# A change to a kernel

A Trainium2 kernel in raw Bass. Each change is traced through the code before it is run; then its result is given, and at the end why.

## The inputs

From the reference program:

~~~python
D_MODEL = 1024
BATCH = 1
SEQ = 256
DEPTH = 1
GRID_W = 64
CTX_LEN = 256
EPS = 1e-6
GLA_HEADS = 4
GLA_DK = 64
GLA_DV = 128
GLA_QK = GLA_HEADS * GLA_DK
GLA_V = GLA_HEADS * GLA_DV
GLA_RANK = 16
GLA_GATE_NORM = 16.0
GLA_CHUNK = 16
SSD_HEADDIM = 64
SSD_INNER = 512
SSD_HEADS = SSD_INNER // SSD_HEADDIM
SSD_GROUPS = 2
SSD_HEADS_PER_GROUP = SSD_HEADS // SSD_GROUPS
SSD_STATE = 128
SSD_CHUNK = 128
SSD_CONV_DIM = SSD_INNER + 2 * SSD_GROUPS * SSD_STATE
SSD_CONV_K = 3
MIX_WIDTH = GLA_V + SSD_INNER
IN_SPLITS = (GLA_QK, GLA_QK, GLA_V, GLA_V, GLA_RANK, SSD_INNER, SSD_CONV_DIM, SSD_HEADS)
IN_DIM = sum(IN_SPLITS)
IN_OFFSETS = tuple(int(o) for o in np.cumsum(IN_SPLITS)[:-1])
N_EXPERTS = 32
TOP_K = 4
D_FF = 1024
SWIGLU_LIMIT = 7.0
SWIGLU_ALPHA = 1.702
MOE_BLOCK = 256
kernel_name = "hybrid_gla_ssd_moe_prefix_dit"
~~~

The reference program's inputs, by name, type and shape:

~~~text
x: float32 [1, 256, 1024]
c: float32 [1, 1024]
ctx: float32 [1, 256, 1024]
c_ctx: float32 [1024]
w_mod: float32 [1, 1024, 6144]
b_mod: float32 [1, 6144]
norm1: float32 [1, 1024]
w_in: float32 [1, 1024, 3096]
gla_w_gk_up: float32 [1, 2, 16, 256]
gla_b_gk: float32 [1, 2, 256]
gla_norm: float32 [1, 128]
ssd_conv_w: float32 [1, 3, 3, 1024]
ssd_conv_b: float32 [1, 1024]
ssd_dt_bias: float32 [1, 2, 8]
ssd_A_log: float32 [1, 2, 8]
ssd_D: float32 [1, 8]
ssd_norm: float32 [1, 512]
w_out: float32 [1, 1024, 1024]
norm2: float32 [1, 1024]
w_router: float32 [1, 1024, 32]
b_router: float32 [1, 32]
w_gate_up: float32 [1, 32, 1024, 2048]
b_gate_up: float32 [1, 32, 2048]
w_down: float32 [1, 32, 1024, 1024]
b_down: float32 [1, 32, 1024]
final_norm: float32 [1024]
~~~

## The kernel

This version passes the check below. Parts that the changes do not touch are left out, as marked.

~~~python
from contextlib import ExitStack
import concourse.bass as bass
from concourse import mybir
F32 = mybir.dt.float32
I32 = mybir.dt.int32
ALU = mybir.AluOpType
ACT = mybir.ActivationFunctionType
AX = mybir.AxisListType
P = 128
D = 1024
KC = D // P
T = 256
TX = 256
NT = T // P
EPS = 1e-6
GH, DK, DV = 4, 64, 128
RANK = 16
GATE_NORM = 16.0
BLK = 64
NB = T // BLK
NPT = P // BLK
KNEAR, KV = NPT * P, NPT * (P + T)
CLAMP = 40.0
SH, HP, SG, NS = 8, 64, 2, 128
HPG = SH // SG
SI = SH * HP
GRID = 64
ROWS = T // GRID
NE = 32
FF = 1024
SLOTS = 64
NJ = NE + 15
FEW = 4
LIMIT, ALPHA = 7.0, 1.702
UNIT = 2048
N_SMALL = 11
NSLOT = 12
FSLOT = 10
N_MOD1, N_IN, N_MOD2, N_OUT = 8, 12, 16, 4
N_FRONT = N_MOD1 + N_IN + N_MOD2 + N_OUT
SPAN = 384
def bc(ap, shape):
    return ap.to_broadcast(shape)
def job_tables(nc, v, S, step, total, nblk, incl, job_no, w, JE, JQ, ints, ones):
    V = nc.vector
    TT, TS, STT = V.tensor_tensor, V.tensor_scalar, V.scalar_tensor_tensor
# ... lines 47 to 50 left out
        step(STT(out=nblk, in0=total, scalar=b * SLOTS + 0.5, in1=nblk, op0=ALU.is_gt, op1=ALU.add))
# ... lines 52 to 55 left out
    row = lambda ap: bc(ap.rearrange("p (a e) -> p a e", a=1), [P, n, NE])
# ... lines 57 to 71 left out
def layer_kernel(nc, A, out):
    with ExitStack() as ctx:
        def sb(name, cols, parts=P, dt=F32):
            return ctx.enter_context(nc.sbuf_tensor(name, [parts, cols], dt))[:]
        def sem(name):
            return ctx.enter_context(nc.semaphore(name))
        ring = sb("ring", NSLOT * UNIT)
        bank = [ctx.enter_context(nc.psum_tensor(f"bank{i}", [P, 512], F32))[:] for i in range(8)]
        def slot(i):
            return ring[:, i * UNIT:(i + 1) * UNIT]
# ... lines 82 to 107 left out
        gB = sb("gB", 4 * 2 * 257 + 2 * 1536)
# ... lines 109 to 124 left out
        kxT = sb("kxT", 256)
        gS = sb("gS", 256).rearrange("p (d v) -> p d v", d=2)
        sS = sb("sS", 1024).rearrange("p (d c) -> p d c", d=2)
        mask = [sb(f"mask{d}", SPAN) for d in range(2)]
        upper, ones, lower = mask[0][:, 0:P], mask[0][:, P:2 * P], mask[1][:, 0:P]
# ... lines 130 to 132 left out
        cs = sb("cs", KC * 32).rearrange("p (k c) -> p k c", k=KC)
        c_in = sb("c_in", KC * 2).rearrange("p (k c) -> p k c", k=KC)
        modrow = sb("modrow", 1024).rearrange("p (r c) -> p r c", r=2)
# ... lines 136 to 159 left out
        RT, GT = (qv[1][:, i * 2 * (NE + 1):(i + 1) * 2 * (NE + 1)].rearrange("p (t j) -> p t j", t=2) for i in range(2))
        JE, JQ = kx[0][:, 0:NJ + 1], kx[0][:, P:P + NJ + 1]
# ... lines 162 to 168 left out
        SGT = fB[:, 2432:2688].rearrange("p (t c) -> p t c", t=2)
# ... lines 170 to 177 left out
        slot_q = cB[:, 0:2 * T]
        job_no = cB[:, 2 * T:2 * T + NJ + 1]
        loaded = [sem(f"slot{i}_loaded") for i in range(NSLOT)]
        names = """norm_in ones_ready modc_ready hl_ready hx_ready dtT_ready dtt_done gla_sq ssd_sq log_done rank_done mod1_used mod2_used cT_in xT_in small_in late_in consts zeroed cs_ready row1_ready
        sq_ready sq_summed sum_done rinv_ready rstd_ready xh_ready h_ready
        fm_done fm_evac gate_done gate_read soft_arg soft_ready
        tm_done tm_evac misc_filled misc_read conv_ready conv_act
        dt_ready dt_exp dt_sp kvarg_ready exp_ready kvmul_ready
        score_done pt_ready o_done o_copied
        sn_in eac_ready negA_ready rb_done arg_ready segexp_ready segm_ready segm_used ydiag_done
        row2_ready rows_ready silu_ready gst sst gsq ssq mix_ready ex_ready ex_done h2_ready yz_ready sel_made xw_ready seg0
        op_done op_read xnew_ready nsq nst
        s_ready sg_ready sgt_ready sel_ready gather_done xg_ready gu_done gm_ready sig_ready
        act_ready actT_done actT_ready sel_used y_ready sgt_done scat_done moe_used moe_done up_read
        job_tables slots_ready fsq fst out_ready stored dve act pool mr""".split()
        S = {n: sem(n) for n in names}
        class Steps:
            def __init__(self, eng, sm):
                self.eng, self.sm, self.n = eng, sm, 0
            def __call__(self, ins):
                self.n += 1
                ins.then_inc(self.sm, 1)
            def settle(self):
                self.eng.wait_ge(self.sm, self.n)
        MISC = (bank[2], bank[7])
        M_MODT, M_CB, M_B = 0, 1, 3
        M_ACOL = 4
        M_GLA = 5
        M_X = 13
        X_ORDER = (2, 3, 0, 1)
        M_ST = 17
        M_YOFF = 19
        M_ROWS = (23, 24, 25, 26, 29, 30, 31, 32)
        M_MIXT = (27, 28, 33, 34)
        M_H2T = 35
        def in_item_bank(i):
            return bank[3 + i % 2]
        def op_bank(r):
            return bank[(3, 4, 1, 0)[r]]
        def rb_bank(i):
            return bank[(3, 4, 1)[i % 3]]
        FM = [("gk", 0, True)] + [("xbc", m, m < 6) for m in range(8)] + [("k", 0, True), ("k", 1, True),
                                                                       ("q", 0, False), ("q", 1, False)]
        TM = [("dt", 0, 0), ("v", 0, 0), ("v", 0, 1), ("v", 1, 0), ("v", 1, 1),
              ("g", 0, 0), ("g", 1, 0), ("z", 0, 0), ("z", 1, 0)]
        U_IN = N_MOD1
        U_MOD2 = U_IN + N_IN
        U_OUT = U_MOD2 + N_MOD2
        def consumed(u):
            if u < U_IN:
                return S["mod1_used"], u + 1
            if u < U_IN + 6:
                return S["fm_done"], 2 * (u - U_IN) + 3
            if u < U_MOD2:
                return S["tm_done"], (3, 5, 6, 7, 8, 9)[u - U_IN - 6]
            if u < U_OUT:
                return S["mod2_used"], u - U_MOD2 + 1
            return S["op_done"], 4 if u < U_OUT + 2 else 8
        def front_slot(u):
            return slot(u % FSLOT)
        def await_unit(eng, u):
            eng.wait_ge(loaded[u % FSLOT], 16 * (u // FSLOT + 1))
        GU = A["w_gate_up"].rearrange("e (k p) f -> e k p f", p=P)
        DN = A["w_down"].rearrange("e (i k p) f -> e i p k f", p=P, k=2)
        block = ctx.enter_context(nc.Block())
        @block.sync
        def _(sp):
            sp.dma_start(c_in, A["c2"].rearrange("k p c -> p k c")).then_inc(S["cT_in"], 16)
            def front_unit(u):
                if u >= FSLOT:
# ... lines 248 to 265 left out
            def expert_unit(i, gate_up, down):
                dst = slot(i)
                if i < KC:
                    sp.dma_start(dst, gate_up[i]).then_inc(loaded[i], 16)
                else:
                    sp.dma_start(dst.rearrange("p (k n) -> p k n", k=2), down[i - KC]).then_inc(loaded[i], 16)
# ... lines 272 to 277 left out
            def dyn(e):
                return (GU[bass.ds(e, 1)].rearrange("e k p f -> (e k) p f"),
                        DN[bass.ds(e, 1)].rearrange("e i p k f -> (e i) p k f"))
# ... lines 281 to 292 left out
        def _(pool):
# ... lines 294 to 301 left out
            assert len(small) == N_SMALL
            nc.gpsimd.memset(cs, 0.0).then_inc(S["zeroed"], 1)
            nc.gpsimd.memset(mask[0], 1.0).then_inc(S["ones_ready"], 1)
            pool.dma_start(bmodT, A["bmodT"]).then_inc(S["norm_in"], 16)
            pool.dma_start(n1T, A["n1T"]).then_inc(S["norm_in"], 16)
            pool.wait_ge(S["ones_ready"], 1)
            step(nc.gpsimd.memset(mask[1], 1.0))
            step(nc.gpsimd.memset(ident, 0.0))
            step(nc.gpsimd.memset(modrow, 0.0))
            step(nc.gpsimd.iota(
                slot_no.rearrange("p (a s) -> p a s", a=2), [[0, 2], [1, SLOTS]], base=0, channel_multiplier=0,
                allow_small_or_imprecise_dtypes=True))
# ... lines 314 to 327 left out
            step.settle()
            nc.gpsimd.memset(stat, 0.0).then_inc(S["consts"], 1)
            for dst, src in small:
                pool.dma_start(dst, src).then_inc(S["small_in"], 16)
            for g in range(4):
                pool.dma_start(modrow[32 * g:32 * g + 1], A["b_mod2"][:, g:g + 1, :].rearrange("r g c -> g r c")
                               ).then_inc(S["mr"], 16)
            pool.wait_ge(S["misc_filled"], M_MODT + 1)
            pool.dma_start(snrow, A["ssd_norm"].partition_broadcast(P)).then_inc(S["sn_in"], 16)
            pool.wait_ge(S["kvmul_ready"], 4)
            pool.wait_ge(S["o_done"], 2)
            pool.dma_start(wr, A["w_router"].rearrange("(k p) e -> p k e", p=P)).then_inc(S["late_in"], 16)
            pool.dma_start(n2row, A["norm2"].partition_broadcast(P)).then_inc(S["late_in"], 16)
            pool.dma_start(fnrow, A["final_norm"].partition_broadcast(P)).then_inc(S["late_in"], 16)
            pool.wait_ge(S["ydiag_done"], SH)
            pool.wait_ge(S["segm_ready"], 2 * SH)
            pool.dma_start(x_tm, A["x"].rearrange("(t p) c -> p t c", p=P)).then_inc(S["late_in"], 16)
            pool.dma_start(brows, A["b_moe"]).then_inc(S["late_in"], 16)
            pool.wait_ge(S["op_done"], 8)
            nc.gpsimd.iota(job_no, [[1, NJ + 1]], base=0, channel_multiplier=0,
                           allow_small_or_imprecise_dtypes=True).then_inc(S["slots_ready"], 1)
            nc.gpsimd.iota(slot_q.rearrange("p (q a s) -> p q a s", a=2, s=SLOTS), [[SLOTS, T // SLOTS], [0, 2], [1, SLOTS]],
                           base=0, channel_multiplier=0, allow_small_or_imprecise_dtypes=True).then_inc(S["slots_ready"], 1)
        @block.scalar
        def _(sc):
            step = Steps(sc, S["act"])
            A_ = nc.scalar.activation
# ... lines 355 to 380 left out
            def conv_silu(m):
                n = T + TX if m < 6 else T
                sc.wait_ge(S["conv_ready"], m + 1)
                A_(conv[:, m, 0:n], conv[:, m, 0:n], ACT.Silu).then_inc(S["conv_act"], 1)
# ... lines 385 to 394 left out
            def tm_evac(i):
                kind, half, c = TM[i]
                b = in_item_bank(len(FM) + i)
                sc.wait_ge(S["tm_done"], i + 1)
                if kind == "dt":
                    A_(dtr, b[:, 0:4 * SH].rearrange("p (t h) -> p t h", t=4), ACT.Copy).then_inc(S["tm_evac"], 1)
                    return
                col = {"v": 0, "g": 512, "z": 1024}[kind] + 256 * half
                dst = (vx if c else vgz)[:, :, col:col + 256]
                A_(dst, b.rearrange("p (t c) -> p t c", t=2), ACT.Copy).then_inc(S["tm_evac"], 1)
# ... lines 405 to 411 left out
            def decay_exps(n):
                d = n % 2
                b = n % 2
                up = 1.0 / GATE_NORM
                sc.wait_ge(S["kvarg_ready"], n + 1)
                sgn = -1.0 if d == 0 else 1.0
                A_(kv[n], kv[n], ACT.Exp, scale=sgn * up).then_inc(S["exp_ready"], 1)
                A_(qv[b], qv[b], ACT.Exp, scale=-sgn * up).then_inc(S["exp_ready"], 1)
                if d == 0:
                    A_(qd[n], pre[:, n, 0, 1:T + 1], ACT.Exp, scale=up).then_inc(S["exp_ready"], 1)
                    A_(kx[b], pre[:, n, 1, 1:TX + 1], ACT.Exp, scale=-up,
                       bias=stat[:, 16 + n:17 + n]).then_inc(S["exp_ready"], 1)
                else:
                    A_(qd[n], pre[:, n, 0, 0:T], ACT.Exp, scale=-up,
                       bias=stat[:, 16 + n:17 + n]).then_inc(S["exp_ready"], 1)
                    A_(kx[b], pre[:, n, 1, 0:TX], ACT.Exp, scale=up).then_inc(S["exp_ready"], 1)
            def o_copy(c):
                sc.wait_ge(S["o_done"], c + 1)
                ov_ = o_sb.rearrange("p (t h v) -> p t h v", t=2, h=GH)
                for e in range(2):
                    src = bank[5 + e].rearrange("p (t c v) -> p t c v", t=2, c=2)[:, :, c, :]
                    A_(ov_[:, :, 2 * c + e, :], src, ACT.Copy).then_inc(S["o_copied"], 1)
# ... lines 434 to 444 left out
            decay_exps(3)
            tm_evac(7)
            tm_evac(8)
            sc.wait_ge(S["misc_filled"], M_X + 4)
            o_copy(0)
            o_copy(1)
            sc.wait_ge(S["tm_evac"], len(TM))
            gz = vgz[:, :, 512:1536]
            A_(gz, gz, ACT.Silu).then_inc(S["silu_ready"], 1)
            sc.wait_ge(S["o_copied"], 4)
            for a in range(8):
                last = A_(sqout[:, a * DV:(a + 1) * DV], o_sb[:, a * DV:(a + 1) * DV], ACT.Square,
                          accum_out=stat[:, a:a + 1])
            last.then_inc(S["gla_sq"], 1)
            sc.wait_ge(S["gst"], 1)
            A_(stat[:, 0:8], stat[:, 0:8], ACT.Sqrt).then_inc(S["gsq"], 1)
            def mod_row(i):
                sc.wait_ge(S["misc_filled"], M_ROWS[i] + 1)
                sc.wait_ge(S["misc_read"], M_ROWS[i])
                A_(gB[:, 512 * i:512 * (i + 1)], MISC[M_ROWS[i] % 2], ACT.Identity,
                   bias=1.0 if i in (4, 5) else 0.0).then_inc(S["misc_read"], 1)
            def mix_t(half, t):
                m = M_MIXT[2 * half + t]
                sc.wait_ge(S["misc_filled"], m + 1)
                sc.wait_ge(S["misc_read"], m)
                A_(mixT[:, 4 * half:4 * half + 4, t * P:(t + 1) * P],
                   MISC[m % 2].rearrange("p (q c) -> p q c", q=4), ACT.Copy).then_inc(S["misc_read"], 1)
            for i in range(2 * SH):
                sc.wait_ge(S["arg_ready"], i + 1)
                A_(seg[i % 4], seg[i % 4], ACT.Exp).then_inc(S["segexp_ready"], 1)
                if i in (12, 14):
                    mod_row(i - 12)
                    mod_row(i - 11)
            mix_t(0, 0)
            mix_t(0, 1)
            for t in range(2):
                sc.wait_ge(S["yz_ready"], t + 1)
                for g in range(SG):
                    last = A_(sqout[:, 512 * t + 256 * g:512 * t + 256 * (g + 1)], y_acc[:, 512 * t + 256 * g:512 * t + 256 * (g + 1)],
                              ACT.Square, accum_out=stat[:, 8 + 2 * t + g:9 + 2 * t + g])
            last.then_inc(S["ssd_sq"], 1)
            sc.wait_ge(S["sst"], 1)
            A_(stat[:, 8:12], stat[:, 8:12], ACT.Sqrt).then_inc(S["ssq"], 1)
            for i in range(4, 8):
                mod_row(i)
            mix_t(1, 0)
            mix_t(1, 1)
            def h2_t(t):
                for half in range(2):
                    m = M_H2T + 2 * t + half
                    sc.wait_ge(S["misc_filled"], m + 1)
                    sc.wait_ge(S["misc_read"], m)
                    A_(h2T[:, 4 * half:4 * half + 4, t * P:(t + 1) * P],
                       MISC[m % 2].rearrange("p (q c) -> p q c", q=4), ACT.Copy).then_inc(S["misc_read"], 1)
            for t in range(NT):
                for half in range(2):
# ... lines 501 to 511 left out
            def job(j):
                sc.wait_ge(S["gm_ready"], j + 1)
                A_(sig, gm, ACT.Sigmoid, scale=ALPHA).then_inc(S["sig_ready"], 1)
# ... lines 515 to 533 left out
        def _(pe):
            mm = nc.tensor.matmul
            def misc_begin(i):
                if i >= 2:
                    pe.wait_ge(S["misc_read"], i - 1)
                return MISC[i % 2]
            def mod_unit(u, dst, k, used):
                await_unit(pe, u)
                w = front_slot(u)
                for g in range(4):
                    last = mm(dst[32 * g:32 * g + 32, :], cs[:, k, :], w[:, 512 * g:512 * (g + 1)],
                              start=(k == 0), stop=(k == KC - 1))
                last.then_inc(used, 1)
# ... lines 547 to 580 left out
            def fm_unit(a):
                fm_chunk(a)
                fm_chunk(a + 1)
# ... lines 584 to 594 left out
            def tm_item(i):
                kind, half, c = TM[i]
                n = len(FM) + i
                b = in_item_bank(n)
                if i == 0:
                    pe.wait_ge(S["fm_evac"], n - 1)
                elif i == 1:
                    pe.wait_ge(S["fm_evac"], n - 1)
                else:
                    pe.wait_ge(S["tm_evac"], i - 1)
                if kind == "dt":
                    pe.wait_ge(S["dtT_ready"], 1)
                    for t in range(4):
                        last = nc.tensor.transpose(b[:, SH * t:SH * (t + 1)], dt_fm[:, t * P:(t + 1) * P],
                                                   ident[64:64 + SH, 64:64 + SH])
                    last.then_inc(S["tm_done"], 1)
                    return
                u = U_IN + 6 + {"v": 0, "g": 2, "z": 4}[kind] + half
                await_unit(pe, u)
                w = front_slot(u).rearrange("p (k c) -> p k c", k=KC)
                for t in range(2):
                    for k in range(KC):
                        last = mm(b[:, 256 * t:256 * (t + 1)], hT[:, k, (2 * c + t) * P:(2 * c + t + 1) * P], w[:, k, :],
                                  start=(k == 0), stop=(k == KC - 1))
                last.then_inc(S["tm_done"], 1)
            def acol_sums():
                b = misc_begin(M_ACOL)
                pe.wait_ge(S["dt_exp"], 1)
                for d in range(2):
# ... lines 624 to 631 left out
                    for t in range(2):
# ... lines 633 to 635 left out
                        if both:
                            last = mm(dst, ones, a_tm[:, 3 - t, d, :], start=False, stop=True)
                last.then_inc(S["misc_filled"], 1)
            for i in range(3):
                tm_item(i)
            pe.wait_ge(S["conv_act"], 8)
            for g in range(SG):
                b = misc_begin(M_CB + g)
                for jt in range(2):
                    last = mm(b[:, 256 * jt:256 * (jt + 1)], conv[:, 4 + g, jt * P:(jt + 1) * P], conv[:, 6 + g, 0:T],
                              start=True, stop=True)
                last.then_inc(S["misc_filled"], 1)
            b = misc_begin(M_B)
            for t in range(2):
                for g in range(SG):
                    last = nc.tensor.transpose(b[:, (2 * t + g) * P:(2 * t + g + 1) * P],
                                               conv[:, 4 + g, (2 + t) * P:(3 + t) * P], ident)
            last.then_inc(S["misc_filled"], 1)
            def gla_scores(n):
                c, d = divmod(n, 2)
                kb, qb = kv[n], qv[n % 2]
                pe.wait_ge(S["kvmul_ready"], n + 1)
                for e in range(2):
                    rows = slice(64 * e, 64 * e + 64)
                    b = bank[e]
                    if n >= 1:
                        pe.wait_ge(S["pt_ready"], 2 * (n - 1) + e + 1)
                    elif e == 0:
                        pe.wait_ge(S["row1_ready"], 1)
                    else:
                        pe.wait_ge(S["rinv_ready"], 1)
                    for blk in range(NB):
                        near = (blk < NPT) == (d == 0)
                        i4 = blk % NPT
                        q = qb[rows, blk * BLK:(blk + 1) * BLK]
                        if near:
                            col = (0 if d == 0 else 2 * P) + i4 * BLK
                            last = mm(b[:, col:col + BLK], kb[rows, i4 * P:(i4 + 1) * P], q, start=True, stop=True)
                        else:
                            for jt in range(2):
                                col = (1 + jt if d == 0 else jt) * P + i4 * BLK
                                last = mm(b[:, col:col + BLK],
                                          kb[rows, KNEAR + T * i4 + P * jt:KNEAR + T * i4 + P * (jt + 1)], q,
                                          start=True, stop=True)
                    last.then_inc(S["score_done"], 1)
                b = misc_begin(M_GLA + 2 * n)
                for t in range(2):
                    last = nc.tensor.transpose(b[:, t * P:(t + 1) * P], kx[n % 2][:, t * P:(t + 1) * P], ident)
                last.then_inc(S["misc_filled"], 1)
                b = misc_begin(M_GLA + 2 * n + 1)
                pe.wait_ge(S["misc_read"], M_GLA + 2 * n + 1)
                pe.wait_ge(S["tm_evac"], 5)
                for e in range(2):
                    h = 2 * c + e
                    for t in range(2):
                        last = mm(b[64 * e:64 * e + 64, 0:DV], kxT[:, t * P + 64 * e:t * P + 64 * e + 64],
                                  vx[:, t, h * DV:(h + 1) * DV], start=(t == 0), stop=(t == 1))
                last.then_inc(S["misc_filled"], 1)
            def gla_out(c):
                pe.wait_ge(S["pt_ready"], 4 * (c + 1))
                pe.wait_ge(S["misc_read"], M_GLA + 4 * (c + 1))
                if c == 0:
                    pe.wait_ge(S["gate_read"], 4)
                for e in range(2):
                    h = 2 * c + e
                    rows = slice(64 * e, 64 * e + 64)
                    for t in range(2):
                        dst = bank[5 + e][:, (2 * t + c) * DV:(2 * t + c + 1) * DV]
                        terms = [(0, 0, 0), (1, 0, 0), (1, 1, 1)] if t == 0 else [(0, 0, 1), (0, 1, 2), (1, 1, 2)]
                        for x, (d, jt, s) in enumerate(terms):
                            mm(dst, pt[:, d, e, s * P:(s + 1) * P], vgz[:, jt, h * DV:(h + 1) * DV],
                               start=(x == 0), stop=False)
                        for d in range(2):
                            last = mm(dst, qd[2 * c + d][rows, t * P:(t + 1) * P], gS[rows, d, :], start=False, stop=(d == 1))
                last.then_inc(S["o_done"], 1)
            def x_t(i):
                b = misc_begin(M_X + i)
                t = X_ORDER[i]
                for m in range(4):
                    last = nc.tensor.transpose(b[:, m * P:(m + 1) * P], conv[:, m, t * P:(t + 1) * P], ident)
                last.then_inc(S["misc_filled"], 1)
            acol_sums()
            tm_item(3)
# ... lines 719 to 724 left out
            tm_item(7)
            gla_scores(2)
            tm_item(8)
            gla_scores(3)
            x_t(0)
            x_t(1)
            gla_out(1)
            x_t(2)
            x_t(3)
            for d in range(2):
                b = misc_begin(M_ST + d)
                pe.wait_ge(S["xw_ready"], d + 1)
                for g in range(SG):
                    for t in range(2):
                        last = mm(b[:, 256 * g:256 * (g + 1)], b_tm[:, t, g, :], xw[:, t, d, 256 * g:256 * (g + 1)],
                                  start=(t == 0), stop=(t == 1))
                last.then_inc(S["misc_filled"], 1)
            pe.wait_ge(S["pt_ready"], 8)
            for m in range(4):
                mod_unit(U_MOD2 + m, bank[0], m, S["mod2_used"])
            for t in range(2):
                for d in range(2):
                    b = misc_begin(M_YOFF + 2 * t + d)
                    pe.wait_ge(S["misc_read"], M_ST + d + 1)
                    for g in range(SG):
                        last = mm(b[:, 256 * g:256 * (g + 1)], conv[:, 6 + g, t * P:(t + 1) * P],
                                  sS[:, d, 256 * g:256 * (g + 1)], start=True, stop=True)
                    last.then_inc(S["misc_filled"], 1)
            def row_sums(i):
                h, d = divmod(i, 2)
                b = rb_bank(i)
                if i >= 3:
                    pe.wait_ge(S["arg_ready"], i - 2)
                elif i == 0:
                    pe.wait_ge(S["tm_evac"], len(TM))
                tri = (upper, lower)[d]
                a = [bc(a_tm[:, t, d, h:h + 1], [P, P]) for t in range(2)]
                for t in range(2):
                    dst = b[:, t * P:(t + 1) * P]
                    both = t == 1 - d
                    last = mm(dst, a[t], tri, start=True, stop=not both)
                    if both:
                        last = mm(dst, a[1 - t], ones, start=False, stop=True)
                last.then_inc(S["rb_done"], 1)
            def ssd_out(h):
                pe.wait_ge(S["segm_ready"], 2 * h + 2)
                if h == 0:
                    pe.wait_ge(S["o_copied"], 4)
                for t in range(2):
                    dst = bank[5 + t][:, h * HP:(h + 1) * HP]
                    terms = [(0, 0, 0), (1, 0, 0), (1, 1, 1)] if t == 0 else [(0, 0, 1), (0, 1, 2), (1, 1, 2)]
                    for x, (d, jt, s) in enumerate(terms):
                        last = mm(dst, seg[(2 * h + d) % 4][:, s * P:(s + 1) * P], xdt[:, jt, d, h * HP:(h + 1) * HP],
                                  start=(x == 0), stop=(x == 2))
                last.then_inc(S["ydiag_done"], 1)
            for i in range(3):
                row_sums(i)
            def mod_row(i):
                b = misc_begin(M_ROWS[i])
                pe.wait_ge(S["row2_ready"], i // 4 + 1)
                g = 32 * (i % 4)
                mm(b, ones[g:g + 1, :], modrow[g:g + 1, i // 4, :], start=True, stop=True
                   ).then_inc(S["misc_filled"], 1)
            def mix_t(half, t):
                b = misc_begin(M_MIXT[2 * half + t])
                pe.wait_ge(S["mix_ready"], half + 1)
                for q in range(4):
                    col = 512 + (4 * half + q) * P
                    last = nc.tensor.transpose(b[:, q * P:(q + 1) * P], vgz[:, t, col:col + P], ident)
                last.then_inc(S["misc_filled"], 1)
            for h in range(SH):
                for m in range(2 * h + 4, min(2 * h + 6, 2 * KC)):
                    if m == KC:
                        pe.wait_ge(S["row2_ready"], 1)
                    mod_unit(U_MOD2 + m, bank[0], m % KC, S["mod2_used"])
                for i in (2 * h + 3, 2 * h + 4):
                    if i < 2 * SH:
                        row_sums(i)
                if h in (5, 6):
                    mod_row(2 * (h - 5))
                    mod_row(2 * (h - 5) + 1)
                if h == 7:
                    mix_t(0, 0)
                    mix_t(0, 1)
                ssd_out(h)
            def out_proj(r, half):
                t, c = divmod(r, 2)
                for k in range(4 * half, 4 * half + 4):
                    await_unit(pe, U_OUT + k // 2)
                    w = front_slot(U_OUT + k // 2)[:, (k % 2) * 1024 + c * 512:(k % 2) * 1024 + c * 512 + 512]
                    last = mm(op_bank(r), mixT[:, k, t * P:(t + 1) * P], w, start=(k == 0), stop=(k == KC - 1),
                              skip_group_check=True)
                last.then_inc(S["op_done"], 1)
            pe.wait_ge(S["misc_read"], M_MIXT[1] + 1)
            pe.wait_ge(S["arg_ready"], 2 * SH)
            for r in range(4):
                if r == 3:
                    pe.wait_ge(S["row2_ready"], 2)
                out_proj(r, 0)
            for i in range(4, 8):
                mod_row(i)
            mix_t(1, 0)
            mix_t(1, 1)
            pe.wait_ge(S["misc_read"], M_MIXT[3] + 1)
            for r in range(4):
                out_proj(r, 1)
            def gate_up_bias(j):
                pe.wait_ge(S["sel_ready"], j + 1)
                for b, col in ((bank[0], 0), (bank[1], FF)):
                    for half in range(2):
                        mm(b[64 * half:64 * half + 64, :], job_sel, brows[:, col + 512 * half:col + 512 * half + 512],
                           start=True, stop=False)
            for t in range(2):
                for half in range(2):
                    b = misc_begin(M_H2T + 2 * t + half)
                    pe.wait_ge(S["h2_ready"], 2 * t + half + 1)
                    for q in range(4):
                        k = 4 * half + q
# ... lines 843 to 859 left out
            def acc(t, half):
                return bank[4 + 2 * t + half]
            def gather(j):
                pe.wait_ge(S["s_ready"], j + 1)
                for k in range(KC):
                    for t in range(2):
                        last = mm(bank[3][:, k * SLOTS:(k + 1) * SLOTS], h2[:, t, k * P:(k + 1) * P], S_j[:, t, :],
                                  start=(t == 0), stop=(t == 1))
                last.then_inc(S["gather_done"], 1)
            gather(0)
            def scatter(jobs, first=False, final=False):
                pe.wait_ge(S["y_ready"], jobs + 1)
                pe.wait_ge(S["sgt_ready"], jobs + 1)
                for t in range(2):
                    for half in range(2):
                        rows = slice(64 * half, 64 * half + 64)
                        last = mm(acc(t, half), SGT[rows, t, :], ysb[rows, :], start=first, stop=final,
                                  skip_group_check=True)
                return last
# ... lines 879 to 933 left out
        def _(v):
            V = nc.vector
            step = Steps(v, S["dve"])
            TT, TS, STT = V.tensor_tensor, V.tensor_scalar, V.scalar_tensor_tensor
            def misc_wait(i):
                v.wait_ge(S["misc_filled"], i + 1)
                return MISC[i % 2]
            def misc_read(ins):
                ins.then_inc(S["misc_read"], 1)
# ... lines 943 to 949 left out
            V.tensor_copy(modrow1, bank[0]).then_inc(S["row1_ready"], 1)
# ... lines 951 to 1025 left out
            def args(n):
                d, b = n % 2, n % 2
                off = 1 if d == 0 else 0
                src = pre[:, n, 0, off:off + T]
                lim = CLAMP * GATE_NORM
                clip = (-lim, ALU.max) if d == 0 else (lim, ALU.min)
                if n >= 2:
                    v.wait_ge(S["score_done"], 2 * (n - 1))
                for blk in range(NB):
                    near = (blk < NPT) == (d == 0)
                    i4 = blk % NPT
                    ref = pre[:, n, 0, blk * BLK + BLK // 2:blk * BLK + BLK // 2 + 1]
                    if near:
                        dst = kv[n][:, i4 * P:(i4 + 1) * P]
                        s = src[:, 0:P] if d == 0 else src[:, P:2 * P]
                    else:
                        dst = kv[n][:, KNEAR + i4 * T:KNEAR + (i4 + 1) * T]
                        s = src
                    step(TS(dst, s, ref, clip[0], ALU.subtract, clip[1]))
                    last = TS(qv[b][:, blk * BLK:(blk + 1) * BLK], src[:, blk * BLK:(blk + 1) * BLK], ref,
                              -clip[0], ALU.subtract, ALU.min if d == 0 else ALU.max)
                    if blk < NB - 1:
                        step(last)
                last.then_inc(S["kvarg_ready"], 1)
            def mults(n):
                c, d = divmod(n, 2)
                b = n % 2
                v.wait_ge(S["exp_ready"], 4 * (n + 1))
                kn = k_fm[:, c, 0:P] if d == 0 else k_fm[:, c, P:2 * P]
                near = kv[n][:, 0:KNEAR].rearrange("p (b j) -> p b j", b=NPT)
                far = kv[n][:, KNEAR:KV].rearrange("p (b j) -> p b j", b=NPT)
                step(TT(near, near, bc(kn.rearrange("p (a j) -> p a j", a=1), [P, NPT, P]), ALU.mult))
                step(TT(far, far, bc(k_fm[:, c, 0:T].rearrange("p (a j) -> p a j", a=1), [P, NPT, T]), ALU.mult))
                step(TT(qv[b], qv[b], q_fm[:, c, :], ALU.mult))
                step(TT(qd[n], qd[n], q_fm[:, c, :], ALU.mult))
                TT(kx[b], kx[b], k_fm[:, c, T:T + TX], ALU.mult).then_inc(S["kvmul_ready"], 1)
            def scores(n):
                c, d = divmod(n, 2)
                if n == 0:
                    v.wait_ge(S["kvarg_ready"], 1)
                if n >= 2:
                    v.wait_ge(S["o_done"], 1)
                for e in range(2):
                    v.wait_ge(S["score_done"], 2 * n + e + 1)
                    TT(pt[:, d, e, :], bank[e][:, 0:SPAN], mask[d], ALU.mult).then_inc(S["pt_ready"], 1)
                misc_read(V.tensor_copy(kxT, misc_wait(M_GLA + 2 * n)[:, 0:256]))
                misc_read(V.tensor_copy(gS[:, d, :], misc_wait(M_GLA + 2 * n + 1)[:, 0:DV]))
            args(0)
            v.wait_ge(S["negA_ready"], 1)
            v.wait_ge(S["dt_sp"], 1)
# ... lines 1076 to 1080 left out
            step.settle()
            TS(a_tm, a_tm, -1.0, None, ALU.mult).then_inc(S["dt_exp"], 1)
            args(1)
            for g in range(SG):
                b = misc_wait(M_CB + g)
                step(TT(cbm[:, 0, g, 0:256], b[:, 0:256], mask[0][:, 0:256], ALU.mult))
                step(TT(cbm[:, 0, g, 256:384], b[:, 384:512], mask[0][:, 256:384], ALU.mult))
# ... lines 1088 to 1160 left out
            def seg_mult(i):
                h, d = divmod(i, 2)
                v.wait_ge(S["segexp_ready"], i + 1)
                TT(seg[i % 4], seg[i % 4], cbm[:, d, h // HPG, :], ALU.mult).then_inc(S["segm_ready"], 1)
            v.wait_ge(S["o_done"], 2)
            seg_arg(0)
            for i in range(2 * SH):
# ... lines 1168 to 1170 left out
                if i == 4:
                    v.wait_ge(S["gsq"], 1)
                    v.wait_ge(S["silu_ready"], 1)
                    for a in range(8):
                        o = o_sb[:, a * DV:(a + 1) * DV]
                        step(STT(out=o, in0=o, scalar=stat[:, a:a + 1], in1=gnrow, op0=ALU.mult, op1=ALU.mult))
                if i == 6:
                    step.settle()
                    gv = vgz[:, :, 512:1024]
                    TT(gv, gv, o_sb.rearrange("p (t c) -> p t c", t=2), ALU.mult).then_inc(S["mix_ready"], 1)
                if i == 3:
                    v.wait_ge(S["mr"], 64)
                    v.wait_ge(S["mod2_used"], KC)
                    TT(modrow[:, 0, :], bank[0], modrow[:, 0, :], ALU.add).then_inc(S["row2_ready"], 1)
            v.wait_ge(S["segm_ready"], 2 * SH)
            v.wait_ge(S["mod2_used"], 2 * KC)
            TT(modrow[:, 1, :], bank[0], modrow[:, 1, :], ALU.add).then_inc(S["row2_ready"], 1)
            v.wait_ge(S["ydiag_done"], SH)
            for t in range(2):
                step(TT(ya[:, t, :], ya[:, t, :], bank[5 + t], ALU.add))
            step.settle()
            for t in range(2):
                TT(ya[:, t, :], ya[:, t, :], vgz[:, t, 1024:1536], ALU.mult).then_inc(S["yz_ready"], 1)
            v.wait_ge(S["ssd_sq"], 1)
            step(TS(stat[:, 8:12], stat[:, 8:12], SG / SI, EPS, ALU.mult, ALU.add))
            step.settle()
            V.reciprocal(stat[:, 8:12], stat[:, 8:12]).then_inc(S["sst"], 1)
            v.wait_ge(S["ssq"], 1)
            v.wait_ge(S["sn_in"], 16)
            for t in range(2):
# ... lines 1201 to 1282 left out
            def select_tokens(slots, own):
                for t in range(2):
                    last = TS(S_j[:, t, :], slots, own[:, t, :], None, ALU.is_equal)
                last.then_inc(S["s_ready"], 1)
            def select_gates(slots2, own, gate):
                for t in range(2):
                    last = TS(SG_j[:, t, :], slots2, own[:, t, :], gate[:, t, :], ALU.is_equal, ALU.mult)
                last.then_inc(S["sg_ready"], 1)
            def select_expert(j):
                TS(job_sel, part_no[0:NE, :], JE[0:NE, bass.ds(j, 1)], None, ALU.is_equal).then_inc(S["sel_ready"], 1)
            def xg_copy(j):
                v.wait_ge(S["gather_done"], j + 1)
                V.tensor_copy(xg.rearrange("p k s -> p (k s)"), bank[3]).then_inc(S["xg_ready"], 1)
# ... lines 1296 to 1358 left out
def kernel(**inputs):
# ... lines 1360 to 1398 left out
    arrays, A = {}, {}
    for name, a in arr.items():
        a = np.ascontiguousarray(a)
        arrays[f"in_{name}"] = a
        A[name] = nc.dram_tensor(f"in_{name}", a.shape, mybir.dt.from_np(a.dtype), kind="ExternalInput").ap()
    out = nc.dram_tensor("out_0", (1, T, D), F32, kind="ExternalOutput").ap()
# ... lines 1405 to 1407 left out
~~~

## The check

Each version is built for the chip and then run in the instruction-level simulator with its race detector on. The run must end, and the outputs must be finite and agree with the reference within bounds. A version can fail by a data race, a semaphore race, a deadlock, NaN or inf, wrong values, a read of memory that it has not written, or a refusal by the build. The simulator fills memory that was never written with NaN and refuses most reads of bytes that still belong to an earlier tile.

## Change 1, to the kernel above

~~~diff
--- before.py
+++ after.py
@@ -178,14 +178,14 @@
         slot_q = cB[:, 0:2 * T]
         job_no = cB[:, 2 * T:2 * T + NJ + 1]
         loaded = [sem(f"slot{i}_loaded") for i in range(NSLOT)]
-        names = """norm_in ones_ready modc_ready hl_ready hx_ready dtT_ready dtt_done gla_sq ssd_sq log_done rank_done mod1_used mod2_used cT_in xT_in small_in late_in consts zeroed cs_ready row1_ready
+        names = """norm_in modsum_ready ones_ready modc_ready hl_ready hx_ready dtT_ready dtt_done gla_sq ssd_sq log_done rank_done mod1_used mod2_used cT_in xT_in small_in late_in consts zeroed cs_ready row1_ready
         sq_ready sq_summed sum_done rinv_ready rstd_ready xh_ready h_ready
         fm_done fm_evac gate_done gate_read soft_arg soft_ready
         tm_done tm_evac misc_filled misc_read conv_ready conv_act
         dt_ready dt_exp dt_sp kvarg_ready exp_ready kvmul_ready
         score_done pt_ready o_done o_copied
         sn_in eac_ready negA_ready rb_done arg_ready segexp_ready segm_ready segm_used ydiag_done
-        row2_ready rows_ready silu_ready gst sst gsq ssq mix_ready ex_ready ex_done h2_ready yz_ready sel_made xw_ready seg0
+        rows_ready silu_ready gst sst gsq ssq mix_ready ex_ready ex_done h2_ready yz_ready sel_made xw_ready seg0
         op_done op_read xnew_ready nsq nst
         s_ready sg_ready sgt_ready sel_ready gather_done xg_ready gu_done gm_ready sig_ready
         act_ready actT_done actT_ready sel_used y_ready sgt_done scat_done moe_used moe_done up_read
@@ -202,20 +202,20 @@
         MISC = (bank[2], bank[7])
         M_MODT, M_CB, M_B = 0, 1, 3
         M_ACOL = 4
-        M_GLA = 5
-        M_X = 13
+        M_ROWS = (11, 12, 13, 14, 27, 28, 29, 30)
+        M_GLA = (5, 7, 9, 15)
+        M_X = 17
         X_ORDER = (2, 3, 0, 1)
-        M_ST = 17
-        M_YOFF = 19
-        M_ROWS = (23, 24, 25, 26, 29, 30, 31, 32)
-        M_MIXT = (27, 28, 33, 34)
+        M_ST = 21
+        M_YOFF = 23
+        M_MIXT = (31, 32, 33, 34)
         M_H2T = 35
         def in_item_bank(i):
             return bank[3 + i % 2]
         def op_bank(r):
             return bank[(3, 4, 1, 0)[r]]
         def rb_bank(i):
-            return bank[(3, 4, 1)[i % 3]]
+            return bank[(3, 4, 1, 0)[i % 4]]
         FM = [("gk", 0, True)] + [("xbc", m, m < 6) for m in range(8)] + [("k", 0, True), ("k", 1, True),
                                                                        ("q", 0, False), ("q", 1, False)]
         TM = [("dt", 0, 0), ("v", 0, 0), ("v", 0, 1), ("v", 1, 0), ("v", 1, 1),
@@ -231,7 +231,8 @@
             if u < U_MOD2:
                 return S["tm_done"], (3, 5, 6, 7, 8, 9)[u - U_IN - 6]
             if u < U_OUT:
-                return S["mod2_used"], u - U_MOD2 + 1
+                r, k = divmod(u - U_MOD2, KC)
+                return (S["mod2_used"], KC * r + k + 1) if k else (S["misc_filled"], M_ROWS[4 * r + 3] + 1)
             return S["op_done"], 4 if u < U_OUT + 2 else 8
         def front_slot(u):
             return slot(u % FSLOT)
@@ -307,7 +308,6 @@
             pool.wait_ge(S["ones_ready"], 1)
             step(nc.gpsimd.memset(mask[1], 1.0))
             step(nc.gpsimd.memset(ident, 0.0))
-            step(nc.gpsimd.memset(modrow, 0.0))
             step(nc.gpsimd.iota(
                 slot_no.rearrange("p (a s) -> p a s", a=2), [[0, 2], [1, SLOTS]], base=0, channel_multiplier=0,
                 allow_small_or_imprecise_dtypes=True))
@@ -334,6 +334,22 @@
                                ).then_inc(S["mr"], 16)
             pool.wait_ge(S["misc_filled"], M_MODT + 1)
             pool.dma_start(snrow, A["ssd_norm"].partition_broadcast(P)).then_inc(S["sn_in"], 16)
+            for r in range(2):
+                acc = front_slot(U_MOD2 + KC * r)
+                for k in range(KC):
+                    u = U_MOD2 + KC * r + k
+                    await_unit(pool, u)
+                    if k == 0:
+                        nc.gpsimd.tensor_scalar(acc, acc, cs[:, 0, 0:1], None, ALU.mult).then_inc(S["mod2_used"], 1)
+                    else:
+                        pool.wait_ge(S["mod2_used"], KC * r + k)
+                        nc.gpsimd.scalar_tensor_tensor(out=acc, in0=front_slot(u), scalar=cs[:, k, 0:1], in1=acc,
+                                                       op0=ALU.mult, op1=ALU.add).then_inc(S["mod2_used"], 1)
+                pool.wait_ge(S["mod2_used"], KC * (r + 1))
+                pool.wait_ge(S["mr"], 64)
+                for g in range(4):
+                    row = acc[32 * g:32 * g + 1, 512 * g:512 * (g + 1)]
+                    nc.gpsimd.tensor_tensor(row, row, modrow[32 * g:32 * g + 1, r, :], ALU.add).then_inc(S["modsum_ready"], 1)
             pool.wait_ge(S["kvmul_ready"], 4)
             pool.wait_ge(S["o_done"], 2)
             pool.dma_start(wr, A["w_router"].rearrange("(k p) e -> p k e", p=P)).then_inc(S["late_in"], 16)
@@ -425,6 +441,11 @@
                     A_(qd[n], pre[:, n, 0, 0:T], ACT.Exp, scale=-up,
                        bias=stat[:, 16 + n:17 + n]).then_inc(S["exp_ready"], 1)
                     A_(kx[b], pre[:, n, 1, 0:TX], ACT.Exp, scale=up).then_inc(S["exp_ready"], 1)
+            def mod_row(i):
+                sc.wait_ge(S["misc_filled"], M_ROWS[i] + 1)
+                sc.wait_ge(S["misc_read"], M_ROWS[i])
+                A_(gB[:, 512 * i:512 * (i + 1)], MISC[M_ROWS[i] % 2], ACT.Identity,
+                   bias=1.0 if i in (4, 5) else 0.0).then_inc(S["misc_read"], 1)
             def o_copy(c):
                 sc.wait_ge(S["o_done"], c + 1)
                 ov_ = o_sb.rearrange("p (t h v) -> p t h v", t=2, h=GH)
@@ -445,6 +466,8 @@
             decay_exps(3)
             tm_evac(7)
             tm_evac(8)
+            for i in range(4):
+                mod_row(i)
             sc.wait_ge(S["misc_filled"], M_X + 4)
             o_copy(0)
             o_copy(1)
@@ -458,11 +481,6 @@
             last.then_inc(S["gla_sq"], 1)
             sc.wait_ge(S["gst"], 1)
             A_(stat[:, 0:8], stat[:, 0:8], ACT.Sqrt).then_inc(S["gsq"], 1)
-            def mod_row(i):
-                sc.wait_ge(S["misc_filled"], M_ROWS[i] + 1)
-                sc.wait_ge(S["misc_read"], M_ROWS[i])
-                A_(gB[:, 512 * i:512 * (i + 1)], MISC[M_ROWS[i] % 2], ACT.Identity,
-                   bias=1.0 if i in (4, 5) else 0.0).then_inc(S["misc_read"], 1)
             def mix_t(half, t):
                 m = M_MIXT[2 * half + t]
                 sc.wait_ge(S["misc_filled"], m + 1)
@@ -473,8 +491,8 @@
                 sc.wait_ge(S["arg_ready"], i + 1)
                 A_(seg[i % 4], seg[i % 4], ACT.Exp).then_inc(S["segexp_ready"], 1)
                 if i in (12, 14):
-                    mod_row(i - 12)
-                    mod_row(i - 11)
+                    mod_row(i - 8)
+                    mod_row(i - 7)
             mix_t(0, 0)
             mix_t(0, 1)
             for t in range(2):
@@ -485,8 +503,6 @@
             last.then_inc(S["ssd_sq"], 1)
             sc.wait_ge(S["sst"], 1)
             A_(stat[:, 8:12], stat[:, 8:12], ACT.Sqrt).then_inc(S["ssq"], 1)
-            for i in range(4, 8):
-                mod_row(i)
             mix_t(1, 0)
             mix_t(1, 1)
             def h2_t(t):
@@ -651,6 +667,12 @@
                     last = nc.tensor.transpose(b[:, (2 * t + g) * P:(2 * t + g + 1) * P],
                                                conv[:, 4 + g, (2 + t) * P:(3 + t) * P], ident)
             last.then_inc(S["misc_filled"], 1)
+            def mod_row(i):
+                b = misc_begin(M_ROWS[i])
+                pe.wait_ge(S["modsum_ready"], 4 * (i // 4 + 1))
+                g = i % 4
+                mm(b, ones, front_slot(U_MOD2 + KC * (i // 4))[:, 512 * g:512 * (g + 1)], start=True, stop=True
+                   ).then_inc(S["misc_filled"], 1)
             def gla_scores(n):
                 c, d = divmod(n, 2)
                 kb, qb = kv[n], qv[n % 2]
@@ -678,12 +700,12 @@
                                           kb[rows, KNEAR + T * i4 + P * jt:KNEAR + T * i4 + P * (jt + 1)], q,
                                           start=True, stop=True)
                     last.then_inc(S["score_done"], 1)
-                b = misc_begin(M_GLA + 2 * n)
+                b = misc_begin(M_GLA[n])
                 for t in range(2):
                     last = nc.tensor.transpose(b[:, t * P:(t + 1) * P], kx[n % 2][:, t * P:(t + 1) * P], ident)
                 last.then_inc(S["misc_filled"], 1)
-                b = misc_begin(M_GLA + 2 * n + 1)
-                pe.wait_ge(S["misc_read"], M_GLA + 2 * n + 1)
+                b = misc_begin(M_GLA[n] + 1)
+                pe.wait_ge(S["misc_read"], M_GLA[n] + 1)
                 pe.wait_ge(S["tm_evac"], 5)
                 for e in range(2):
                     h = 2 * c + e
@@ -693,7 +715,7 @@
                 last.then_inc(S["misc_filled"], 1)
             def gla_out(c):
                 pe.wait_ge(S["pt_ready"], 4 * (c + 1))
-                pe.wait_ge(S["misc_read"], M_GLA + 4 * (c + 1))
+                pe.wait_ge(S["misc_read"], M_GLA[2 * c + 1] + 2)
                 if c == 0:
                     pe.wait_ge(S["gate_read"], 4)
                 for e in range(2):
@@ -725,6 +747,8 @@
             tm_item(7)
             gla_scores(2)
             tm_item(8)
+            for i in range(4):
+                mod_row(i)
             gla_scores(3)
             x_t(0)
             x_t(1)
@@ -739,9 +763,6 @@
                         last = mm(b[:, 256 * g:256 * (g + 1)], b_tm[:, t, g, :], xw[:, t, d, 256 * g:256 * (g + 1)],
                                   start=(t == 0), stop=(t == 1))
                 last.then_inc(S["misc_filled"], 1)
-            pe.wait_ge(S["pt_ready"], 8)
-            for m in range(4):
-                mod_unit(U_MOD2 + m, bank[0], m, S["mod2_used"])
             for t in range(2):
                 for d in range(2):
                     b = misc_begin(M_YOFF + 2 * t + d)
@@ -753,8 +774,8 @@
             def row_sums(i):
                 h, d = divmod(i, 2)
                 b = rb_bank(i)
-                if i >= 3:
-                    pe.wait_ge(S["arg_ready"], i - 2)
+                if i >= 4:
+                    pe.wait_ge(S["arg_ready"], i - 3)
                 elif i == 0:
                     pe.wait_ge(S["tm_evac"], len(TM))
                 tri = (upper, lower)[d]
@@ -777,14 +798,9 @@
                         last = mm(dst, seg[(2 * h + d) % 4][:, s * P:(s + 1) * P], xdt[:, jt, d, h * HP:(h + 1) * HP],
                                   start=(x == 0), stop=(x == 2))
                 last.then_inc(S["ydiag_done"], 1)
-            for i in range(3):
+            pe.wait_ge(S["pt_ready"], 8)
+            for i in range(4):
                 row_sums(i)
-            def mod_row(i):
-                b = misc_begin(M_ROWS[i])
-                pe.wait_ge(S["row2_ready"], i // 4 + 1)
-                g = 32 * (i % 4)
-                mm(b, ones[g:g + 1, :], modrow[g:g + 1, i // 4, :], start=True, stop=True
-                   ).then_inc(S["misc_filled"], 1)
             def mix_t(half, t):
                 b = misc_begin(M_MIXT[2 * half + t])
                 pe.wait_ge(S["mix_ready"], half + 1)
@@ -793,16 +809,12 @@
                     last = nc.tensor.transpose(b[:, q * P:(q + 1) * P], vgz[:, t, col:col + P], ident)
                 last.then_inc(S["misc_filled"], 1)
             for h in range(SH):
-                for m in range(2 * h + 4, min(2 * h + 6, 2 * KC)):
-                    if m == KC:
-                        pe.wait_ge(S["row2_ready"], 1)
-                    mod_unit(U_MOD2 + m, bank[0], m % KC, S["mod2_used"])
-                for i in (2 * h + 3, 2 * h + 4):
+                for i in (2 * h + 4, 2 * h + 5):
                     if i < 2 * SH:
                         row_sums(i)
                 if h in (5, 6):
-                    mod_row(2 * (h - 5))
-                    mod_row(2 * (h - 5) + 1)
+                    mod_row(4 + 2 * (h - 5))
+                    mod_row(5 + 2 * (h - 5))
                 if h == 7:
                     mix_t(0, 0)
                     mix_t(0, 1)
@@ -818,11 +830,7 @@
             pe.wait_ge(S["misc_read"], M_MIXT[1] + 1)
             pe.wait_ge(S["arg_ready"], 2 * SH)
             for r in range(4):
-                if r == 3:
-                    pe.wait_ge(S["row2_ready"], 2)
                 out_proj(r, 0)
-            for i in range(4, 8):
-                mod_row(i)
             mix_t(1, 0)
             mix_t(1, 1)
             pe.wait_ge(S["misc_read"], M_MIXT[3] + 1)
@@ -1068,8 +1076,9 @@
                 for e in range(2):
                     v.wait_ge(S["score_done"], 2 * n + e + 1)
                     TT(pt[:, d, e, :], bank[e][:, 0:SPAN], mask[d], ALU.mult).then_inc(S["pt_ready"], 1)
-                misc_read(V.tensor_copy(kxT, misc_wait(M_GLA + 2 * n)[:, 0:256]))
-                misc_read(V.tensor_copy(gS[:, d, :], misc_wait(M_GLA + 2 * n + 1)[:, 0:DV]))
+                v.wait_ge(S["misc_read"], M_GLA[n])
+                misc_read(V.tensor_copy(kxT, misc_wait(M_GLA[n])[:, 0:256]))
+                misc_read(V.tensor_copy(gS[:, d, :], misc_wait(M_GLA[n] + 1)[:, 0:DV]))
             args(0)
             v.wait_ge(S["negA_ready"], 1)
             v.wait_ge(S["dt_sp"], 1)
@@ -1178,13 +1187,7 @@
                     step.settle()
                     gv = vgz[:, :, 512:1024]
                     TT(gv, gv, o_sb.rearrange("p (t c) -> p t c", t=2), ALU.mult).then_inc(S["mix_ready"], 1)
-                if i == 3:
-                    v.wait_ge(S["mr"], 64)
-                    v.wait_ge(S["mod2_used"], KC)
-                    TT(modrow[:, 0, :], bank[0], modrow[:, 0, :], ALU.add).then_inc(S["row2_ready"], 1)
             v.wait_ge(S["segm_ready"], 2 * SH)
-            v.wait_ge(S["mod2_used"], 2 * KC)
-            TT(modrow[:, 1, :], bank[0], modrow[:, 1, :], ALU.add).then_inc(S["row2_ready"], 1)
             v.wait_ge(S["ydiag_done"], SH)
             for t in range(2):
                 step(TT(ya[:, t, :], ya[:, t, :], bank[5 + t], ALU.add))
~~~

### Trace

1. The hunks, in order.
 - Names: `modsum_ready` in, `row2_ready` out.
 - MISC numbering: `M_GLA` becomes a tuple; `M_ROWS`, `M_X`, `M_ST`, `M_YOFF` and `M_MIXT` move. `rb_bank` gains bank 0.
 - `consumed`: new release for the first unit of each mod2 half.
 - Pool: `modrow` memset dropped; a multiply-accumulate over ring slots added, then four row adds per half.
 - ACT: `mod_row(0..3)` move before the `o_copy` calls; `mod_row(4..7)` move to `i in (12, 14)`.
 - PE: `mod_row` becomes an all-ones matmul over a ring slot; the mod2 matmuls go; `row_sums` runs four ahead.
 - DVE: `scores` gains a `misc_read` wait; the two `modrow` adds go.

2. MISC order. PE fills GLA 5-10, rows 11-14, GLA 15-16, X 17-20, ST 21-22, YOFF 23-26, rows 27-30, MIXT 31-34, H2T 35 on. There is no gap or repeat.
 - Is parity kept? `M_GLA` 5, 7, 9, 15 are all odd, so bank 7 and then bank 2.
 - `mod_row(0)` on PE waits `misc_read` 10. ACT waits `misc_filled` 12 and `misc_read` 11, so DVE's item 10 is read first.
 - ACT's reads raise `misc_read` to 15. `scores(3)` now has `v.wait_ge(S["misc_read"], M_GLA[n])`, which is 15. Closed by that line.
 - For n = 0 the wait is 5, needing items 0-4 read. The reader of `M_ACOL` is left out. PE's fill of item 6 already needs count 5, so item 4 must be read before item 5 for that count to be meaningful.

3. Pool arithmetic. Units 20-27 occupy slots 0-7 and units 28-35 slots 8, 9, 0-5. `acc` is slot 0, then slot 8.
 - Each product waits `mod2_used` at `KC*r+k`, so the in-place chain is ordered even across Q7 cores, whose consecutive instructions are no barrier (the Trainium skill, GPSIMD Engine Reference).
 - The row adds start at partitions 0, 32, 64, 96 after `mod2_used` 8 or 16 and `mr` 64 (four DMAs of 16). Only the DMA-written partitions of `modrow` are read, so the missing memset is harmless.
 - Column 0 of `cs` is the one that gave output row 32g before. `misc_filled` 1 comes after PE has used `cs`, so it is written.
 - `ones` transposed times `acc` sums 128 partitions into every row, including the bias once. The value equals the old broadcast. All operands are SBUF, so Pool touches no PSUM.

4. Can the slots deadlock or be overwritten early?
 - Unit 30 reuses slot 0 and waits `consumed(20)`: `misc_filled` 15, the completion of `mod_row(3)`. Unit 31 waits `mod2_used` 2. Unit 38 reuses slot 8 and waits `misc_filled` 31.
 - Units 27, 28, 29 need `tm_done` 7, 8, 9; PE issues `tm_item(8)` before `mod_row(0)`.
 - `out_proj(r, 0)` needs units 36 and 37, whose slots are released at `mod2_used` 7 and 8. Unit 38 needs `mod_row(7)`, issued at h = 6. No cycle appears. The body of `front_unit` is left out.

5. Bank 0 as the fourth row-sum bank. `pt_ready` 8 precedes `row_sums(0..3)`, so DVE's score reads are done. `row_sums(4)` waits `arg_ready` 1, and the last, 15, waits 12. `out_proj` into bank 0 follows `arg_ready` 16. Whether `seg_arg` uses `rb_bank` is on left-out lines.

6. ACT's moved writes into `gB`. The tile is `4 * 2 * 257 + 2 * 1536` = 5128 columns. `mod_row(i)` writes columns 512i to 512i+511, so all eight cover 0-4095. What lives there while the moved writes run?
 - `pre` is indexed `[:, n, 0|1, 0..256]` with n of 0-3: 4*2*257 = 2056 columns.
 - `pt[:, d, e, :]` is 2*2*384 = 1536 columns, and `cbm[:, d, g, :]` is also 1536. These match the two terms of 1536.
 - `vgz` is 2 by 1536 as well. Could it be the tenant? At 2056 its t = 0 z part is 3080-3591, and old `mod_row(6)` wrote 3072-3583 before `mix_t(1, 0)` transposed that range; at 0, old rows 1 overwrote the g part before `mix_t(0, 0)`. The passing kernel excludes both.
 - Four `kv` tiles of 768 also sum to 3072, so the identification is strong by form but not printed.

7. Rows 0-3 with `pre` at 0. They write 0-2047. The last `pre` readers are `args(3)`, reached through `kvarg_ready` 4 in `decay_exps(3)`, and ACT's own earlier reads, covered by the `misc_read` waits of `mod_row`. Closed.

8. Rows 4-7 with `pre`, `pt`, `cbm` in that order: `cbm` starts at 3592. `mod_row(7)` writes 3584-4095, so `cbm` columns 0-503, which are d = 0, g = 0 and the first 120 of d = 0, g = 1.
 - ACT issues it at i = 14, right after the `Exp` that raises `segexp_ready` to 15.
 - DVE's `seg_mult(14)` has h = 7, d = 0, g = 1; it waits only `segexp_ready` 15 and reads `cbm[:, 0, 1, :]`.
 - ACT's write waits `misc_filled` 31 and `misc_read` 30. PE's `mod_row(7)` is issued at h = 6, before `ssd_out(6)` and before any wait on `segm_ready` 15. Nothing orders the write after DVE's read.
 - With `cbm` before `pt`, rows 4-6 cover 2048-3583 and hit the blocks that `seg_mult(12)` to `seg_mult(15)` read; same outcome.
 - Before the change, `for i in range(4, 8): mod_row(i)` stood after `sc.wait_ge(S["sst"], 1)`, which follows `segm_ready` 16 on DVE. The move loses that ordering.

9. Removed waits. DVE's `mod2_used` and `mr` waits went with the adds; the Pool wait on `mr` replaces the latter. `modrow` has no other printed reader.

10. Weighing. MISC numbering, slot release and Pool arithmetic close. The remaining fault is ACT's early write of rows 4-7 into `gB` while DVE still multiplies by `cbm`, conditional on `cbm` being one of the 1536-column tenants, as the tile's size suggests. The forecast is a data race, with some doubt for the unseen layout.

Verdict before the run: it fails with a data race (chance of passing: 36 in 100).

### Result

The version was refused by the build.

~~~text
ValueError: I-319: Engine Pool is invalid for TensorScalarPtr instruction. Must be DVE. A scalar_tensor_tensor runs only on the Vector engine (DVE), and the compiler refuses the program. Use nc.vector.scalar_tensor_tensor
  line 1408, in kernel: layer_kernel(nc, A, out)
  line 293, in layer_kernel: @block.gpsimd
  line 346, in _: nc.gpsimd.scalar_tensor_tensor(out=acc, in0=front_slot(u), scalar=cs[:, k, 0:1], in1=acc,
~~~

## Trying a fix

I-319 refuses the `nc.gpsimd.scalar_tensor_tensor` at line 346: that form runs only on the Vector engine. The change put it in Pool's mod2 loop for every `k` above 0. The traceback names that call, so the `tensor_scalar` of `k == 0`, with pointer scalar `cs[:, 0, 0:1]`, had already been accepted. The trace checked the arithmetic and the ordering of this chain but not which engine has the instruction. A repair has to supply multiply and add as two Pool instructions, so that the sum stays off PE and DVE. The product can overwrite `front_slot(u)`, which has no other reader. A wait must separate it from the add, since consecutive Pool instructions are no barrier; `step` and `step.settle()` give it. Only the add may raise `mod2_used`, which releases the slot. No other printed Pool line uses this form.

~~~diff
--- before.py
+++ after.py
@@ -344,6 +344,7 @@
                     else:
                         pool.wait_ge(S["mod2_used"], KC * r + k)
-                        nc.gpsimd.scalar_tensor_tensor(out=acc, in0=front_slot(u), scalar=cs[:, k, 0:1], in1=acc,
-                                                       op0=ALU.mult, op1=ALU.add).then_inc(S["mod2_used"], 1)
+                        step(nc.gpsimd.tensor_scalar(front_slot(u), front_slot(u), cs[:, k, 0:1], None, ALU.mult))
+                        step.settle()
+                        nc.gpsimd.tensor_tensor(acc, acc, front_slot(u), ALU.add).then_inc(S["mod2_used"], 1)
                 pool.wait_ge(S["mod2_used"], KC * (r + 1))
                 pool.wait_ge(S["mr"], 64)
~~~

Both new instructions have forms that Pool already uses in the change. The product waits for the slot's load, the add for the product and the earlier sum, and the reload for the add, so counts and slot release are unchanged. The refusal should go. What it hid may now show: step 8's early write of rows 4 to 7 into `gB`, beside `seg_mult`, is a race if `cbm` lies there. That layout is not printed, so the doubt stays large. Chance of passing: 50 in 100.

The patched version failed with a data race.

~~~text
RaceCondition: Serialization hazard (Pool instruction with Q7 core 0 reading SBUF partitions 32-47 then Pool instruction with Q7 core 2 reading SBUF partitions 32-47): the earlier instruction is Pool instruction #54 and engine Pool is only synchronized with Pool instructions through #52 when the current instruction issues; two Q7 cores both reading, or both writing, the same 16 SBUF partitions at the same time can corrupt data and hang the Pool engine (seen on trn2 hardware). Make the Pool engine wait for the earlier instruction's completion before it issues the current one.
Earlier instruction:
I-355 :  PL TensorTensor out=[dt.float32@ring_set+786944:[[24576, 1], [1, 512]]] in=[dt.float32@ring_set+786944:[[24576, 1], [1, 512]], dt.float32@modrow_set+32768:[[1024, 1], [1, 512]]] op=AluOpType.add  update:S[modsum_ready]++1
Current instruction:
[cut]
~~~

### A second try, on top of the first

The refusal is gone; a fault that it hid now shows. The earlier instruction, I-355, adds `modrow` to `ring` at offset 786944 = 32 * 24576 + 512: partition 32, column 512, so `g == 1` of `r == 0`. Cores are counted from the operand's start partition, so core 0 reads partitions 32-47. The current instruction is cut, but its core 2 on those partitions fits a start at 0: likely the `k == 0` `tensor_scalar` of `r == 1`. Before it the change waits only for a loaded unit, never for the row adds; trace step 3 missed this. Pool must wait for all four adds of a half before its next full-height instruction. `modsum_ready` counts them, so one wait after the `g` loop closes both halves. The adds themselves need none between them: each uses core 0 on its own partitions.

~~~diff
--- before.py
+++ after.py
@@ -352,4 +352,5 @@
                     row = acc[32 * g:32 * g + 1, 512 * g:512 * (g + 1)]
                     nc.gpsimd.tensor_tensor(row, row, modrow[32 * g:32 * g + 1, r, :], ALU.add).then_inc(S["modsum_ready"], 1)
+                pool.wait_ge(S["modsum_ready"], 4 * (r + 1))
             pool.wait_ge(S["kvmul_ready"], 4)
             pool.wait_ge(S["o_done"], 2)
~~~

The wait asks for 4, then 8, exactly what the adds issued so far supply, so it cannot deadlock. Pool's next products and sums, and the later `iota` calls, then start after every shifted row add. The earlier side is covered by the `mod2_used` wait. The main doubt is step 8: rows 4 to 7 enter `gB` while `seg_mult` runs, which is harmless if the two 1536-column parts hold `kv` and a race if they hold `cbm`. Chance of passing: 62 in 100.

The patched version passed the check.

The run confirms both patches together, in the simulator only: the patched version was not run on a chip. The patch cures the fault and keeps the change. For `r == 1` the hazard does not need the wait: the `iota` calls already wait `op_done` 8, which follows `modsum_ready` 8 through PE's `mod_row`. A wait only before the second half would serve. After the second half the present one only holds Pool's next DMAs behind the row adds.

## Why change 1 failed

The rule comes from the message: a `scalar_tensor_tensor` "runs only on the Vector engine (DVE)". Memory and shapes play no part. Before the change PE formed these sums and DVE added `modrow`, so Pool needed no such instruction.

The second fault has its own rule. Pool's cores are counted from the start partition of the operand, so a shifted start gives the same 16 partitions to another core. Two cores may not both read, or both write, those partitions at once, a hazard that is real on trn2, even where the bytes differ: `acc` is slot 0 and then slot 8. The two instructions are parted by a wait that follows the earlier one's completion, directly or through another engine. Before the change neither the row adds nor the products stood on Pool.

On a chip. The build refuses this version, so no program exists and nothing reaches a chip.

The trace in hindsight. Step 3 missed two things. It closed with "All operands are SBUF, so Pool touches no PSUM", which checks the memory of the operands but assumes that Pool may issue the opcode. The printed code gave a sign: the only other visible bindings of this instruction are `V.scalar_tensor_tensor` on the Vector engine, and the Pool call was new.

Step 3 also listed the row adds' start partitions 0, 32, 64 and 96 and said that Pool's consecutive instructions are no barrier, but applied that only to the chain of sums. It never asked what the next half waits for after the row adds.

Its line "Each product waits `mod2_used` at `KC*r+k`" is not true of k = 0, which has no such wait. For the data that product needs none, since it reads only its loaded slot and `cs`; at r = 1 it did need a wait for the row adds. Step 10 then counted the Pool arithmetic as closed, which neither the opcode nor the row adds allowed.

Step 8 carried the forecast too far. It rested on `cbm` lying inside `gB`, which step 6 drew from matching sizes and itself called not printed. The patched version keeps the early `mod_row(4..7)` on ACT and passed with the race detector on, which speaks against that race under the simulator.

To carry over. When a change moves arithmetic to another engine, check each opcode against that engine before tracing its operands: here `scalar_tensor_tensor` is refused on Pool, while the patched version's `tensor_scalar` and `tensor_tensor` build there. On Pool, check also that instructions with different start partitions are parted by a wait where two cores would both read, or both write, the same 16 partitions.
